# A change to a kernel

A Trainium2 kernel in Tile. Each change is traced through the code before it is run; then its result is given, and at the end why.

## The inputs

From the reference program:

~~~python
D_MODEL = 1024
BATCH = 1
SEQ = 256
DEPTH = 2
A_HEADS = 4
A_KEY_DIM = 128
A_VAL_DIM = 128
A_KEY_WIDTH = A_HEADS * A_KEY_DIM
A_WIDTH = A_HEADS * A_VAL_DIM
HGRN_CHUNK = 64
B_WIDTH = D_MODEL - A_WIDTH
B_BLOCKS = 8
B_BLOCK_DIM = B_WIDTH // B_BLOCKS
B_CONV = 4
RG_C = 8.0
C_HEADS = 16
C_HEAD_DIM = D_MODEL // C_HEADS
Q_BLOCK = 128
D_FF = 2816
FFN_CONV = 3
EPS = 1e-6
N_EVEN = (DEPTH + 1) // 2
N_ODD = DEPTH // 2
EVEN_SIZES = (A_KEY_WIDTH, A_KEY_WIDTH, A_WIDTH, A_WIDTH, B_WIDTH, B_WIDTH)
EVEN_IN = sum(EVEN_SIZES)
ODD_SIZES = (D_MODEL, D_MODEL, D_MODEL, C_HEADS)
ODD_IN = sum(ODD_SIZES)
N_MIXERS = 2
N_EVEN_2 = (DEPTH + 1) // 2
N_ODD_2 = DEPTH // 2
MLA_HEADS = 16
QK_NOPE = 64
QK_ROPE = 32
V_DIM = 64
Q_LORA = 384
KV_LORA = 256
MLA_IN = Q_LORA + KV_LORA + QK_ROPE
ROPE_THETA = 10000.0
NEG_INF = -1e30
S5_GROUP = 16
S5_GROUPS = D_MODEL // S5_GROUP
S5_STATE = 64
DT_MIN = 0.001
DT_MAX = 0.1
N_EXPERTS = 8
TOP_K = 2
D_FF_EXPERT = 3584
def setup_inputs(seed=0):
    out = dict(first_inputs(seed))
    for name, value in second_inputs(seed + 1).items():
        if name != "x":
            out[name + "_2"] = value
    return out
def setup_inputs(seed=0):
    import zlib
    import numpy as np
    out = dict(_drawn_inputs(seed))
    spreads = {}
    factors = {'hgrn_lb_logits': 4.924,
     'rg_ba': 8.0,
     'rg_bx': 8.0,
     'ffn_conv_b': 3.364,
     'mix_norm_2': 2.893,
     'mla_q_norm_2': 8.0,
     'mla_kv_norm_2': 5.224,
     's5_lambda_re_2': 64.0,
     's5_lambda_im_2': 26.824,
     's5_log_dt_2': 39.2,
     's5_b_re_2': 59.384,
     's5_b_im_2': 50.248,
     's5_c_re_2': 29.936,
     's5_c_im_2': 51.24,
     'ffn_norm_2': 3.825}
    for name, (base, spread) in spreads.items():
        noise = np.random.default_rng([zlib.crc32(name.encode()), seed]).standard_normal(out[name].shape)
        drawn = base * np.exp(spread * noise) if base else spread * noise
        out[name] = __import__('jax').numpy.asarray(drawn.astype(out[name].dtype))
    for name, factor in factors.items():
        out[name] = (out[name] * factor).astype(out[name].dtype)
    return out
~~~

## The kernel

This version passes the check below. Parts that the changes do not touch are left out, as marked.

~~~python
import math
from contextlib import ExitStack
import numpy as np
import concourse.bass as bass
import concourse.bacc as _bacc
import concourse.tile as tile
from concourse import mybir
from concourse.bass_utils import run_bass_kernel_spmd
F32 = mybir.dt.float32
F32R = mybir.dt.float32r
BF16 = mybir.dt.bfloat16
I32 = mybir.dt.int32
# ... lines 13 to 17 left out
P = 128
T = 256
D = 1024
KC = D // P
# ... lines 22 to 29 left out
SN = T // SL
HALF = P // 2
# ... lines 32 to 51 left out
        self.parts, self.at, self.n = [], {}, 0
# ... lines 53 to 55 left out
        self.at[name] = (self.n, a.shape[1])
# ... lines 57 to 60 left out
def _kpc(w, c):
    k, n = w.shape
    return np.ascontiguousarray(w.reshape(k // P, P, n // c, c).transpose(2, 1, 0, 3))
# ... lines 64 to 76 left out
def layout(I):
# ... lines 78 to 96 left out
    pk.add("foxb", fb)
# ... lines 98 to 133 left out
    o["w_ev"] = _kpc(np.concatenate(order, axis=1), 256)
# ... lines 135 to 138 left out
        o["w_fd%d" % l] = _rows(I["ffn_w_down"][l], 2)
    w = I["odd_w_in"][0]
    o["w_oqk"] = _pairs(w[:, :1024], w[:, 1024:2048])
    o["w_ov"] = _kpc(w[:, 2048:3072], 256)
    o["w_of"] = _kpc(w[:, 3072:], 16)[0]
# ... lines 144 to 150 stand in the diff
    )
    o["w_uqr"] = _kpc(w[:, :512], 512)[0]
    o["w_uqn"] = _kpc(w[:, 512:], 256)
    w = I["mla_w_ukv_2"][0].reshape(256, 16, 2, 64).transpose(0, 2, 1, 3).reshape(256, 2048)
    o["w_uk"] = _kpc(w[:, :1024], 256)
    o["w_uv"] = _kpc(w[:, 1024:], 512)
# ... lines 157 to 159 left out
    o["w_s5"] = _kpc(I["s5_w_in_2"][0], 256)
# ... lines 161 to 184 left out
        self.tiles, self.per = tiles, per
# ... lines 186 to 190 left out
class Normed:
    def __init__(self, net, gain):
        self.gain, self.rb, self.early = gain, None, 3
# ... lines 194 to 200 left out
class Net:
    def __init__(self, ctx, tc, i, out, pk_at, cst_at, dbg):
# ... lines 203 to 205 left out
        pool = lambda name, bufs, **k: ctx.enter_context(tc.tile_pool(name=name, bufs=bufs, **k))
# ... lines 207 to 212 left out
        self.whi = pool("whi", 4)
        self.wlo = pool("wlo", 4)
        self.ps_acc = pool("ps_acc", 4, space=PSUM)
        self.ps_g = pool("ps_g", 2, space=PSUM)
# ... lines 217 to 227 left out
        self.before = self.cp.tile([P, P], BF16, name="before")
# ... lines 229 to 251 left out
    def g(self, name, c=None):
        a, n = self.pk_at[name]
        return self.pkt[:, a : a + n] if c is None else self.pkt[:, a + c : a + c + 1]
    def nm(self, s):
        self.n += 1
        return "%s_%d" % (s, self.n)
    def tl(self, pool, tag, shape, dt=F32, bufs=None):
        return pool.tile(shape, dt, tag=tag, name=self.nm(tag), bufs=bufs)
    def dump(self, name, ap):
# ... lines 261 to 267 stand in the diff
        n = int(np.prod(shape[1:]))
        if raw is None:
            if self.lent and self.turn_no == len(self.raws) - 1:
                pool, tag, bufs = self.lent.pop(0)
            else:
                self.turn_no += 1
                pool, tag, bufs = self.raws[self.turn_no % len(self.raws)], "raw", None
            raw = self.tl(pool, tag, [P, n], bufs=bufs)
            flat = view
            if len(shape) == 3:
                flat = view.rearrange("p a b -> p (a b)")
            elif len(shape) == 4:
                flat = view.rearrange("p a b c -> p (a b c)")
            nc.sync.dma_start(raw, flat)
        pieces = min(d for d in range(1, shape[1] + 1) if shape[1] % d == 0 and n // d <= 1024)
        his, los = [], []
        m, per = n // pieces, shape[1] // pieces
        for q in range(pieces):
            src = raw[:, q * m : (q + 1) * m]
            if q in whole:
                his.append(src.rearrange("p (a b) -> p a b", a=per))
                los.append(None)
                continue
            hi = self.tl(self.whi, "hi", [P, m], F32R)
            lo = self.tl(self.wlo, "lo", [P, m], F32R)
            with ExitStack() as held:
                if self.hold:
                    for ins in self.hold.pop(0):
                        held.enter_context(self.tc.issue_after(ins))
                self.last_lo = self.split(hi, lo, src)
            for out, t in ((his, hi), (los, lo)):
                if len(shape) == 4:
                    t = t.rearrange("p (a b c) -> p a b c", a=per, b=shape[2])
                else:
                    t = t.rearrange("p (a b) -> p a b", a=per)
                out.append(t)
        return _Pieces(his, per), _Pieces(los, per)
    def mm3(self, out, a, b, start, stop):
        (ah, al), (bh, bl) = a, b
        self.mm(out, ah, bh, start, False)
        self.mm(out, ah, bl, False, False)
        self.mm(out, al, bh, False, stop)
    def fm_tile(self, w, x, ms, kc=KC, ps=None):
        if ps is None:
            ps = self.tl(self.ps_g, "g", [P, len(ms), T])
        for n, m in enumerate(ms):
            for k in range(kc):
                self.mm3(
                    ps[:, n, :],
                    (m(w[0], k), m(w[1], k)),
                    (x[0][:, k, :], x[1][:, k, :]),
                    k == 0,
                    k == kc - 1,
                )
        return ps
    def fm_tiles(self, ws, x, ms):
        pss = [self.tl(self.ps_g, "g", [P, len(ms), T]) for _ in ws]
        for k in range(KC):
            for w, ps in zip(ws, pss):
                for n, m in enumerate(ms):
                    self.mm3(
# ... lines 329 to 332 left out
                        k == KC - 1 and n == len(ms) - 1,
                    )
        return pss
    def split(self, hi, lo, src):
        self.last_hi = self.nc.scalar.activation(hi, src, AF.Copy)
# ... lines 338 to 341 left out
        hi = self.tl(pool, "xh", [P, n, T], F32R, bufs=1)
# ... lines 343 to 359 left out
    def rstd(self, sums, warm=False):
# ... lines 361 to 366 left out
        self.normed = [first.ins, last.ins]
# ... lines 368 to 370 left out
        self.nc.scalar.activation(d, after, AF.Abs_reciprocal_sqrt, bias=self.eps, scale=0.0)
    def column(self, row, pool=None):
        ps = self.tl(self.ps_m, "m", [P, 2])
# ... lines 374 to 378 left out
    def wide(self, row, n, rows=P):
        return row[:rows].rearrange("p (o t) -> p o t", o=1).to_broadcast([rows, n, T])
# ... lines 381 to 391 left out
    def order(self, inst, before):
        self.tc.add_manual_dep(
            inst.ins,
            before.ins.name,
# ... lines 396 to 398 left out
    def feed_split(self, h, c):
        nc = self.nc
        x = self.x[:, c, :]
        hi = nc.scalar.activation(h.hi[:, c, :], x, AF.Copy, scale=self.g(h.gain, c))
# ... lines 403 to 405 left out
        nc.vector.scalar_tensor_tensor(
            h.lo[:, c, :], x, self.g(h.gain, c), h.hi[:, c, :].bitcast(F32), op0=ALU.mult, op1=ALU.subtract
        )
    def feed_sum(self, h, c):
# ... lines 410 to 413 left out
        if c == KC - 1:
            h.rb = self.rstd(h.sums)
# ... lines 416 to 419 left out
    def postnorm_add(self, acc, gain, nxt):
        with self.tc.tile_pool(name="pn", bufs=4, reuse_waits="tile") as pn, self.tc.high_priority():
            return self.postnorm_add_(pn, acc, gain, nxt)
    def postnorm_add_(self, pn, acc, gain, nxt):
# ... lines 424 to 438 left out
        rb = self.rstd(sums, True)
# ... lines 440 to 466 left out
    def even_consts(self):
# ... lines 468 to 472 left out
        z, s, s2, sp = (self.tl(tmp, n, [P, 4]) for n in ("spz", "sps", "sp2", "sp"))
# ... lines 474 to 496 left out
    def even_mix(self, ev):
# ... lines 498 to 528 left out
        ps = [fm(0)]
# ... lines 530 to 540 left out
        after = self.tc.issue_after
        for t in range(2):
            qs = q_t[:, 2 * t : 2 * t + 2, :]
            late = normed(2 + t, qs)
# ... lines 545 to 549 left out
        nc.vector.tensor_copy(self.before, self.c("before"))
# ... lines 551 to 562 left out
        nc.scalar.activation(b, b, AF.Exp, scale=-1.0)
# ... lines 564 to 596 left out
        for hp in range(2):
            ps = self.tl(self.ps_acc, "acc", [P, 2, 2, P])
            for j in range(2):
                hd = 2 * hp + j
                for tt in range(2):
                    sl = slice(tt * P, (tt + 1) * P)
# ... lines 603 to 628 left out
        on = big([P, 2, 4, P])
# ... lines 630 to 673 left out
        oa = big()
# ... lines 675 to 708 left out
    def log1p(self, out, z, s, s2):
        nc = self.nc
        nc.vector.tensor_scalar(s, z, 2.0, None, op0=ALU.add)
        nc.vector.reciprocal(s, s)
        nc.vector.tensor_tensor(s, s, z, op=ALU.mult)
        nc.vector.tensor_tensor(s2, s, s, op=ALU.mult)
        nc.vector.tensor_scalar(out, s2, 2.0 / 15.0, 2.0 / 13.0, op0=ALU.mult, op1=ALU.add)
        for k in (11, 9, 7, 5, 3, 1):
            nc.vector.tensor_tensor(out, out, s2, op=ALU.mult)
            nc.vector.tensor_scalar(out, out, 2.0 / k, None, op0=ALU.add)
        nc.vector.tensor_tensor(out, out, s, op=ALU.mult)
    def ffn(self, h, w_up, w_down, act, side={}):
        i = self.i
        with self.tc.tile_pool(name="ff", bufs=2, reuse_waits="tile") as ff:
            early = self.tl(self.ps_acc, "acc", [P, 2, T]) if h.early > 3 else None
            acc = self.acc_banks()
            held = {}
            def downs(t):
                w = self.weights(i[w_down][t])
                self.down(acc, w, [held.pop(2 * t), held.pop(2 * t + 1)], t == 0, t == NFF // 2 - 1)
            ms = [lambda t, k, m=m: t[:, k, m, :] for m in range(2)]
            pss = []
            if h.early > 3:
                pss = self.fm_tiles([self.weights(i[w_up][j]) for j in range(2)], h, ms)
                pss.append(self.fm_tile(self.weights(i[w_up][2]), h, ms, ps=early))
            for j in range(NFF):
                ps = pss.pop(0) if pss else self.fm_tile(self.weights(i[w_up][j]), h, ms)
# ... lines 736 to 741 left out
                held[j] = (ah, al)
                if j in side:
                    with self.tc.issue_after(last.ins):
# ... lines 745 to 749 left out
    def conv_ffn(self, l, h, nxt, side={}):
        nc = self.nc
        def act(ff, j, ps):
            hr = self.tl(ff, "hr", [P, 2, T])
            nc.vector.tensor_tensor(hr, ps, self.wide(h.rb, 2), op=ALU.mult)
# ... lines 755 to 775 left out
    def swiglu(self, h, nxt, side={}):
        nc = self.nc
        def act(ff, j, ps):
            hr = self.tl(ff, "hr", [P, 2, T])
            nc.vector.tensor_tensor(hr, ps, self.wide(h.rb, 2), op=ALU.mult)
# ... lines 781 to 786 left out
    def plain_add(self, acc, nxt):
        with self.tc.high_priority():
# ... lines 789 to 796 left out
    def attend_probs(self, ap, qa, ka, kd, hd, f):
        nc = self.nc
        sc = self.tl(self.ps_acc, "acc", [P, 384])
        q, k = qa[:kd, hd, :], ka[:kd, hd, :]
# ... lines 801 to 814 left out
        nc.scalar.activation(p[:, 0:128], sc[:, 0:128], AF.Exp, bias=mx[:, 0:1], scale=sf[0], accum_out=sm[:, 0:1])
        nc.scalar.activation(p[:, 128:384], sc[:, 128:384], AF.Exp, bias=mx[:, 1:2], scale=sf[1], accum_out=sm[:, 1:2])
# ... lines 817 to 819 left out
        for t, sl in ((0, slice(0, 128)), (1, slice(128, 384))):
            nc.vector.tensor_scalar(p[:, sl], p[:, sl], sm[:, t : t + 1], None, op0=ALU.mult)
        return p
    def attend_values(self, ap, vt, j, po, ps):
        nc = self.nc
        pts = []
        for p in ps:
# ... lines 827 to 830 left out
            nc.scalar.activation(pts[-1], pt, AF.Copy)
# ... lines 832 to 840 left out
    def attend_pairs(self, ap, qa, ka, vt, kd, o, f=None):
        held = {}
        def step(j):
            if j < KC:
                held[j] = [self.attend_probs(ap, qa, ka, kd, hd, f) for hd in (2 * j, 2 * j + 1)]
            if j - 1 in held:
                po = self.tl(self.ps_g, "g", [P, T])
                self.attend_values(ap, vt, j - 1, po, held.pop(j - 1))
                self.split(o[0][:, j - 1, :], o[1][:, j - 1, :], po)
        return step
    def out_proj(self, acc, name, o, t):
        w = self.weights(self.i[name][t])
        self.down(acc, w, [tuple(a[:, k, :] for a in o) for k in (2 * t, 2 * t + 1)], t == 0, t == 3)
    def fox(self, h):
        nc = self.nc
        i = self.i
        with self.tc.tile_pool(name="fx", bufs=2, reuse_waits="tile") as ap:
            qa = self.tl(ap, "qa", [66, 16, T], bufs=1)
            ka = self.tl(ap, "ka", [66, 16, T], bufs=1)
            vt = self.tl(ap, "vt", [P, 2, D], bufs=1)
            nc.gpsimd.memset(qa[64:66], 1.0)
            nc.gpsimd.memset(ka[64:66], 1.0)
            w = self.weights(i["w_of"])
            fl = self.tl(self.ps_g, "g", [16, T])
            wv = self.weights(i["w_ov"][0])
            v0 = self.tl(self.ps_g, "g", [P, 2, 256])
            def values(ps, w, tt, k, start, stop):
                self.mm3(
                    ps[:, tt, :],
                    tuple(a[:, k, tt * P : (tt + 1) * P] for a in h),
                    tuple(a[:, k, :] for a in w),
# ... lines 872 to 874 left out
            for k in range(KC):
                self.mm3(fl, tuple(a[:, k, :] for a in w), tuple(a[:, k, :] for a in h), k == 0, k == KC - 1)
# ... lines 877 to 880 left out
            z = self.tl(ap, "fz", S, bufs=1)
            s1 = self.tl(ap, "fs1", S, bufs=1)
            s2 = self.tl(ap, "fs2", S, bufs=1)
            lp = self.tl(ap, "flp", S, bufs=1)
# ... lines 885 to 902 stand in the diff
                if t > 0:
                    w = self.weights(i["w_ov"][t])
                    pool, tag = (self.ps_acc, "acc") if t == 1 else (self.ps_g, "g")
                    ps = self.tl(pool, tag, [P, 2, 256])
                    for tt in range(2):
                        for k in range(KC):
                            values(ps, w, tt, k, k == 0, k == KC - 1)
                for tt in range(2):
                    nc.scalar.activation(vt[:, tt, t * 256 : (t + 1) * 256], ps[:, tt, :], AF.Copy, scale=rc[:, tt : tt + 1])
            o = self.xpair("att")
# ... lines 913 to 919 stand in the diff
                    nc.vector.tensor_tensor(ka[0:64, 2 * j + b, :], ps[r, 1, :], h.rb[r], op=ALU.mult)
                if j >= 1:
                    step(j - 1)
            step(KC - 1)
# ... lines 924 to 928 left out
    def rint_sub(self, out, v, t):
        nc = self.nc
        M = 12582912.0
        nc.vector.tensor_scalar(t, v, M, M, op0=ALU.add, op1=ALU.subtract)
        nc.vector.tensor_tensor(out, v, t, op=ALU.subtract)
    def turns(self, out, ang, shape, hi_terms=4, lo_terms=3):
        nc = self.nc
        mk = lambda n, dt=F32: self.tl(self.tmp, "tn" + n, shape, dt, bufs=1)
        hi, lo, v, t, f = mk("h"), mk("l"), mk("v"), mk("t"), mk("f")
        nc.vector.tensor_scalar(hi.bitcast(I32), ang.bitcast(I32), -4096, None, op0=ALU.bitwise_and)
        nc.vector.tensor_tensor(lo, ang, hi, op=ALU.subtract)
# ... lines 940 to 967 left out
    def rope_tables(self):
        nc = self.nc
        self.rope = []
        for f in range(2):
            ps = self.tl(self.ps_m, "m", [P, T])
            for t in range(2):
                rep = self.tl(self.tmp, "rrep", [P, 8, 16], bufs=1)
                nc.vector.tensor_copy(
                    rep,
                    self.angles[:, f, 16 * t : 16 * t + 16].rearrange("p (o r) -> p o r", o=1).to_broadcast([P, 8, 16]),
                )
                self.mm(ps[:, t * P : (t + 1) * P], rep.rearrange("p a b -> p (a b)"), self.ident, True, True)
# ... lines 980 to 986 stand in the diff
        t1 = self.tl(ap, tag, S)
        t2 = self.tl(ap, tag, S)
# ... lines 989 to 997 stand in the diff
        scale = 1.0 / math.sqrt(96.0)
        with self.tc.tile_pool(name="ml", bufs=2, reuse_waits="tile") as ap:
            qa = self.tl(ap, "qa", [96, 16, T], bufs=1)
            ka = self.tl(ap, "ka", [96, 16, T], bufs=1)
            vt = self.tl(ap, "vt", [P, 2, D], bufs=1)
            c = self.xpair("lat", 5)
            fs = []
            def lat(ps, m):
                q = m < 3
                if m in (0, 3):
                    fs.append(self.sums())
                sq = self.sq_tile()
                nc.scalar.activation(sq[:, 0, :], ps, AF.Square)
                self.mm(fs[-1], self.ones, sq[:, 0, :], m in (0, 3), m in (2, 4))
                g = self.g("qn", m) if q else self.g("kvn", m - 3)
                nc.scalar.activation(c[0][:, m, :], ps, AF.Copy, scale=g)
                nc.vector.scalar_tensor_tensor(
                    c[1][:, m, :], ps, g, c[0][:, m, :].bitcast(F32), op0=ALU.mult, op1=ALU.subtract
                )
                if m in (2, 4):
                    v = self.tl(ap, "lv", [P, T], bufs=1)
                    t = self.tl(ap, "lt", [P, T], bufs=1)
                    y = self.tl(ap, "ly%d" % m, [P, T], bufs=1)
                    nc.vector.tensor_tensor(t, h.rb, h.rb, op=ALU.mult)
                    nc.vector.scalar_tensor_tensor(v, fs[-1], 1.0 / (384 if q else 256), t, op0=ALU.mult, op1=ALU.mult)
                    nc.vector.tensor_scalar(v, v, EPS, None, op0=ALU.add)
                    nc.scalar.activation(y, v, AF.Abs_reciprocal_sqrt)
                    self.newton(y, v, t)
                    nc.vector.tensor_tensor(y, y, h.rb, op=ALU.mult)
                    fs[-1] = y
            pss = self.fm_tiles(
                [self.weights(i["w_mi"][t]) for t in range(2)],
                h,
                [lambda t, k, m=m: t[:, k, m * P : (m + 1) * P] for m in range(2)],
            )
# ... lines 1033 to 1050 stand in the diff
            nc.sync.dma_start(kd2, kro)
            for b in range(2):
                nc.sync.dma_start(
# ... lines 1054 to 1082 stand in the diff
                for tt in range(2):
                    ps = self.tl(self.ps_g, "g", [P, 512])
                    for k in range(2):
                        self.mm3(
                            ps,
                            tuple(a[:, k, tt * P : (tt + 1) * P] for a in ckv),
                            tuple(a[:, k, :] for a in w),
# ... lines 1090 to 1092 left out
                    nc.scalar.activation(vt[:, tt, n * 512 : (n + 1) * 512], ps, AF.Copy, scale=rkv[:, tt : tt + 1])
            o = self.xpair("att")
            step = self.attend_pairs(ap, qa, ka, vt, 96, o, rq)
            for t in range(4):
                wq = self.weights(i["w_uqn"][t])
                wk = self.weights(i["w_uk"][t])
                pq = self.fm_tile(wq, c, ms((0, 1)), 3)
                pk = self.fm_tile(wk, ckv, ms((0, 1)), 2)
                for m in range(2):
                    for b in range(2):
                        hd = 4 * t + 2 * m + b
                        r = slice(64 * b, 64 * b + 64)
                        nc.scalar.activation(qa[0:64, hd, :], pq[r, m, :], AF.Copy)
                        nc.vector.tensor_tensor(ka[0:64, hd, :], pk[r, m, :], fkv[r], op=ALU.mult)
# ... lines 1107 to 1115 left out
    def acc_exp(self, out, v, shape):
# ... lines 1117 to 1122 left out
        nc.vector.tensor_scalar(n, n, M, None, op0=ALU.subtract)
# ... lines 1124 to 1131 left out
    def cmul(self, outr, outi, ar, ai, br, bi, shape, pool, conj=False, im=None):
# ... lines 1133 to 1138 left out
        nc.vector.tensor_tensor(outr, t1, t2, op=ALU.add if conj else ALU.subtract)
# ... lines 1140 to 1143 left out
        im.tensor_tensor(outi, t3, t4, op=ALU.subtract if conj else ALU.add)
    def s5_coeffs(self):
# ... lines 1146 to 1172 left out
        nc.vector.tensor_scalar(am, a[:, 0, 0, :], 1.0, None, op0=ALU.subtract)
# ... lines 1174 to 1180 left out
        self.et = self.tc.dram_tile([8, P, 4, 2, P], F32, name="s5et")
        self.fd = self.tc.dram_tile([8, P, 2, 4, SL, 32], F32, name="s5fd")
    def s5_tables(self, pool, work):
# ... lines 1184 to 1197 left out
        def level(m, part, parts):
            n = 32 // parts
            js = slice(n * part, n * part + n)
            bc = lambda a: a[:, js].rearrange("p (j o) -> p j o", o=1).to_broadcast([P, n, m])
# ... lines 1202 to 1212 left out
        def small(*ms):
            for m in ms:
# ... lines 1215 to 1226 left out
    def s5_unit(self, pool, c):
# ... lines 1228 to 1231 left out
        co = lambda t, n: t[:, j].rearrange("p (j o) -> p j o", o=1).to_broadcast([P, 4, n])
        ap = lambda k, n: (co(self.apow[:, k, 0, :], n), co(self.apow[:, k, 1, :], n))
        fl = lambda t: t.rearrange("p j k h -> p j (k h)")
        halves = [slice(64 * b, 64 * b + 64) for b in range(2)]
        g = self.tl(pool, "gg", [P, 2, 4, SL, 16])
        gr, gi = g[:, 0], g[:, 1]
        self.cmul(
            gr[:, :, 3, :],
# ... lines 1240 to 1253 left out
        hr, hn = h[:, 0], h[:, 1]
# ... lines 1255 to 1280 left out
        ps = self.tl(self.ps_m, "m", [P, SL, 16])
# ... lines 1282 to 1300 left out
    def s5_units(self, pool, cs, steps=()):
        held = {}
# ... lines 1303 to 1311 left out
    def s5(self, h):
        nc = self.nc
        i = self.i
        with self.tc.tile_pool(name="s5", bufs=2, reuse_waits="tile") as sp:
# ... lines 1316 to 1320 left out
            nc.gpsimd.tensor_tensor(
                skip,
                self.g("s5d").rearrange("p (c o) -> p c o", o=1).to_broadcast(S),
                self.c("dmask").rearrange("p (c o) -> p c o", c=1).to_broadcast(S),
# ... lines 1325 to 1327 left out
            ms = [lambda t, k, m=m: t[:, k, m * P : (m + 1) * P] for m in range(2)]
            def project(t, ps):
                for m in range(2):
                    nc.vector.tensor_tensor(
                        u[:, 2 * t + m],
                        ps[:, m].rearrange("p (n s) -> p s n", s=SL),
                        h.rb.rearrange("p (n s) -> p s n", s=SL),
                        op=ALU.mult,
                    )
            def regroup(t):
                cs = slice(2 * t, 2 * t + 2)
                U = self.tl(sp, "U", [P, 2, 4, SN])
                with self.tc.issue_after(self.last_hi.ins):
                    for q in range(SL):
                        for j in range(4):
                            nc.scalar.activation(
                                U[32 * q : 32 * q + 32, :, j, :], u[32 * j : 32 * j + 32, cs, q, :], AF.Copy
                            )
                return U
            def inner(c, ks, first, last):
                if "W%d" % c not in pcs:
                    W = self.tl(sp, "W", [P, SL, P], bufs=4)
                    nc.gpsimd.tensor_tensor(
                        W.rearrange("p k (g o) -> p k g o", g=8),
                        self.kk[:, c].rearrange("p k (x o) -> p k x o", x=1).to_broadcast([P, SL, 8, 16]),
                        self.c("gmask").rearrange("p (x g o) -> p x g o", x=1, g=8).to_broadcast([P, SL, 8, 16]),
# ... lines 1354 to 1375 left out
            def recur(c, pe):
                js = slice(4 * c, 4 * c + 4)
                bc = lambda t: t[:, js].rearrange("p (o j) n -> p o j n", o=1).to_broadcast(S)
                cs, sn = bc(self.cosn), bc(self.sinn)
                ro = self.tl(sp, "ro", [P, 4, SN])
                nc.gpsimd.tensor_copy(ro, self.rho[:, js].rearrange("p (j o) -> p j o", o=1).to_broadcast([P, 4, SN]))
                nc.gpsimd.memset(ro[:, :, 0:1], 0.0)
# ... lines 1383 to 1387 left out
                for ri, op in ((0, ALU.add), (1, ALU.subtract)):
                    nc.vector.tensor_tensor(t1[:, ri, :, hi], t1[:, ri, :, hi], t2[:, ri, :, hi], op=op)
                    nc.vector.tensor_tensor_scan(
                        z[:, ri].rearrange("p j n -> p (j n)"),
                        ro.rearrange("p j n -> p (j n)"),
# ... lines 1393 to 1402 left out
                nc.vector.tensor_tensor(X[:, 0], t3[:, 0], t4[:, 0], op=ALU.subtract)
# ... lines 1404 to 1434 left out
            ws = [self.weights(i["w_s5"][t]) for t in range(2)]
            for t, ps in enumerate(self.fm_tiles(ws, h, ms)):
                project(t, ps)
            for t in range(2, 4):
                w = self.weights(i["w_s5"][t])
                Us[t - 2] = regroup(t - 2)
                project(t, self.fm_tile(w, h, ms))
# ... lines 1442 to 1444 left out
            for c in range(KC):
                with ExitStack() as held:
                    if last is not None:
                        held.enter_context(self.tc.issue_after(last.ins))
# ... lines 1449 to 1456 left out
                with self.tc.issue_after(last.ins):
# ... lines 1458 to 1465 left out
    def glu(self, gp, y):
        nc = self.nc
        rt = self.rt
        wr = self.tl(gp, "wr", [P, KC, 8])
        nc.gpsimd.dma_start(wr, self.i["w_rt"])
        gr = self.tl(gp, "gr", [P, D], bufs=1)
        nc.gpsimd.dma_start(gr, self.i["mgn"].to_broadcast([P, D]))
        gain = self.g("ffnn1").rearrange("p (k e) -> p k e", e=1).to_broadcast([P, KC, 8])
        nc.gpsimd.tensor_tensor(wr, wr, gain, op=ALU.mult)
        hh = self.tl(rt, "hth", [P, 2, D], F32R)
        hl = self.tl(rt, "htl", [P, 2, D], F32R)
        xo = self.x.rearrange("p (q a) t -> p q a t", a=2)
        lp = self.tl(self.ps_acc, "acc", [P, 2, 8])
        ss = self.tl(self.ps_m, "m", [P, 2])
        def token_major(p):
            ps = self.tl(self.ps_acc, "acc", [P, 2, 2, P])
            for t in range(2):
                for c in range(2):
                    nc.tensor.transpose(ps[:, t, c, :], self.x[:, 2 * p + c, t * P : (t + 1) * P], self.ident)
            sl = slice(2 * p * P, 2 * p * P + 2 * P)
# ... lines 1486 to 1497 stand in the diff
                self.mm(lp[:, t, :], x[:, t * P : (t + 1) * P], wr[:, j, :], j == 0 and t == 0, j == KC - 1 and t == 1)
            sq = self.tl(gp, "sq", [P, T], bufs=2)
            nc.scalar.activation(sq, x, AF.Square)
            for t in range(2):
# ... lines 1502 to 1506 left out
        ms = [lambda t, k, m=m: t[:, k, m, :] for m in range(2)]
        pss = self.fm_tiles([self.weights(self.i["w_gl"][j]) for j in range(2)], y, ms)
        for j in range(KC):
            ps = pss.pop(0) if pss else self.fm_tile(self.weights(self.i["w_gl"][j]), y, ms)
# ... lines 1511 to 1518 left out
        return self.route(gp, lp, ss, hh, hl, xo)
    def route(self, gp, lg, ss, hh, hl, xo):
# ... lines 1521 to 1524 left out
        eq, oh1, oh2, lg2 = mk("eq"), mk("o1"), mk("o2"), mk("l2")
        m, ix = mk("m", [P, 2, 2]), mk("ix", [P, 2, 1])
        io = self.c("iota")[:, 0:8].rearrange("p (t e) -> p t e", t=1).to_broadcast(S)
        def first(oh, src, n):
            nc.vector.tensor_reduce(m[:, :, n : n + 1], src, axis=AX.X, op=ALU.max)
            nc.vector.tensor_tensor(eq, src, m[:, :, n : n + 1].to_broadcast(S), op=ALU.is_lt)
            nc.vector.scalar_tensor_tensor(eq, eq, 8.0, io, op0=ALU.mult, op1=ALU.add)
            nc.vector.tensor_reduce(ix, eq, axis=AX.X, op=ALU.min)
            nc.vector.tensor_tensor(oh, io, ix.to_broadcast(S), op=ALU.is_equal)
        first(oh1, lg, 0)
        nc.vector.scalar_tensor_tensor(lg2, oh1, -3.0e38, lg, op0=ALU.mult, op1=ALU.add)
# ... lines 1536 to 1542 stand in the diff
        self.mm(ps[:, 2, :], self.onesb, selb[:, 1, :], False, False)
        self.mm(ps[:, 0, :], self.before, selb[:, 0, :], False, False)
        self.mm(ps[:, 1, :], self.before, selb[:, 1, :], False, False)
        self.mm(ps[:, 1, :], self.onesb, selb[:, 0, :], False, True)
        seats, rank = self.ranked(gp, mk, ps[:, 2, :])
        nc.vector.scalar_tensor_tensor(pos, ps[:, 0:2, :], 1.0, sel, op0=ALU.add, op1=ALU.mult)
        nc.vector.tensor_scalar(pos, pos, 1.0, None, op0=ALU.subtract)
# ... lines 1550 to 1555 stand in the diff
            self.seated(gp, seats, combp[:, :, :, 0], comb[:, :, :, 0])
            nc.vector.tensor_copy(combp[:, :, :, 1], comb[:, :, :, 1])
        return hh, hl, xo, posp, combp, (pos, comb, rank, who, most)
    def ranked(self, gp, mk, cnt):
        nc = self.nc
        S = [P, 8, 8]
        row = lambda t: t.rearrange("p (a e) -> p a e", a=1).to_broadcast(S)
        col = lambda t: t.rearrange("p (a e) -> p a e", e=1).to_broadcast(S)
# ... lines 1564 to 1572 left out
    def seated(self, gp, seats, out, src):
        S = [P, 2, 8, 8]
        t = self.tl(gp, "seat", S, bufs=1)
        self.nc.vector.tensor_tensor(
            t,
            seats.rearrange("p (o a) e -> p o a e", o=1).to_broadcast(S),
            src.rearrange("p t (o e) -> p t o e", o=1).to_broadcast(S),
# ... lines 1580 to 1582 left out
    def names(self, gp, mk, seats, cnt):
        nc = self.nc
        S = [P, 8, 8]
        row = lambda t: t.rearrange("p (a e) -> p a e", a=1).to_broadcast(S)
# ... lines 1587 to 1596 left out
        nc.vector.tensor_scalar(n2[:, :, 0], n2[:, :, 0], float(HALF), None, op0=ALU.subtract)
# ... lines 1598 to 1602 left out
    def gates(self, mk, S, ss, m, oh1, oh2):
# ... lines 1604 to 1606 left out
        nc.vector.tensor_tensor(g[:, :, 1:2], m[:, :, 1:2], m[:, :, 0:1], op=ALU.subtract)
        for t in range(2):
            nc.scalar.activation(g[:, t, 1:2], g[:, t, 1:2], AF.Exp, scale=rc[:, t : t + 1])
# ... lines 1610 to 1613 left out
        nc.vector.tensor_tensor(oh1, oh1, g[:, :, 0:1].to_broadcast(S), op=ALU.mult)
        nc.vector.tensor_tensor(oh2, oh2, g[:, :, 1:2].to_broadcast(S), op=ALU.mult)
        nc.vector.tensor_tensor(comb[:, :, :, 0], oh1, oh2, op=ALU.add)
        nc.vector.tensor_copy(comb[:, :, :, 1], rc.rearrange("p (t e) -> p t e", e=1).to_broadcast(S))
        return comb
    def expert_picks(self, mp, e0, pos, kinds):
# ... lines 1620 to 1623 left out
        for b, small in enumerate(kinds):
            at = pos[:, :, e0 + b : e0 + b + 1]
            if small:
                S = [P, 2, 2, HALF]
                out = pe[:, :, b, :].rearrange("p t (a j) -> p t a j", a=2)
                io = self.c("iota")[:, 0:HALF].rearrange("p (a b j) -> p a b j", a=1, b=1).to_broadcast(S)
                at = at.rearrange("p t (a b) -> p t a b", a=1).to_broadcast(S)
                xg.append(self.tl(mp, "xgs", [P, KC, P], F32R, bufs=2))
            else:
                S = [P, 2, P]
                out = pe[:, :, b, :]
                io = self.c("iota").rearrange("p (a j) -> p a j", a=1).to_broadcast(S)
                at = at.to_broadcast(S)
# ... lines 1637 to 1639 left out
    def expert_gather(self, picks, r, q):
        nc = self.nc
        pe, xg, kinds = picks
        for part, src in enumerate(r[:2]):
            ps = self.tl(self.ps_m, "m", [P, 2, 2, P])
            for c in range(2):
                cc = 2 * q + c
                for t in range(2):
                    self.mm(
                        ps[:, c, 0 : len(kinds)], src[:, t, cc * P : (cc + 1) * P], pe[:, t], t == 0, t == 1
                    )
            for e, small in enumerate(kinds):
                if small:
                    sl = slice(HALF * part, HALF * part + HALF)
                    dst, src_ = xg[e][:, 2 * q : 2 * q + 2, sl], ps[:, :, e, sl]
                else:
                    dst, src_ = xg[e][:, part, 2 * q : 2 * q + 2, :], ps[:, :, e, :]
                if part == 0:
                    nc.scalar.activation(dst, src_, AF.Copy)
                else:
                    nc.vector.tensor_copy(dst, src_)
    def expert_spread(self, mp, picks, e0, comb):
# ... lines 1662 to 1664 left out
        for e in range(len(picks[2])):
# ... lines 1666 to 1672 left out
            nc.scalar.activation(pet, ps[:, 0:2, :], AF.Copy)
# ... lines 1674 to 1682 left out
    def expert_ffn(self, mp, small, first, e, xg, gs, hooks, final):
        nc = self.nc
        i = self.i
        py = [self.tl(self.ps_g, "g", [P, 512]) for _ in range(2)]
        hts = {}
        def downs(c):
            ht = hts.pop(c)
            for q in range(2):
                w = self.weights(i["w_md"][e, 2 * c + q])
# ... lines 1692 to 1694 left out
                for kk, n in order:
                    f = 4 * c + 2 * q + kk
                    ws = tuple(a[:, kk, 512 * n : 512 * n + 512] for a in w)
                    if small:
                        self.mm_small(py[n], ht[:, 2 * q + kk, :], ws, f == 0, f == 27)
                    else:
                        self.mm3(py[n], tuple(a[:, 2 * q + kk, :] for a in ht), ws, f == 0, f == 27)
        after = self.tc.issue_after
        pend = None
        def turned(c, pt):
# ... lines 1705 to 1772 left out
    def expert_scatter(self, mp, y, pet, xo, ss=None):
# ... lines 1774 to 1784 left out
    def experts(self, mp, r, out):
        nc = self.nc
        xo = r[2]
# ... lines 1788 to 1816 left out
    def leftover(self, mp, r, out):
        nc = self.nc
        xo = r[2]
# ... lines 1820 to 1825 left out
        nc.vector.tensor_scalar(base, base, float(P), None, op0=ALU.add)
# ... lines 1827 to 1854 left out
def mixers(n, tc, upto):
# ... lines 1856 to 1872 left out
    with tc.tile_pool(name="s5p", bufs=1, reuse_waits="tile") as sp:
# ... lines 1874 to 1881 left out
    with tc.tile_pool(name="s5t", bufs=2, reuse_waits="tile") as st:
        with tc.tile_pool(name="s5p", bufs=1, reuse_waits="tile") as sp:
# ... lines 1884 to 1888 left out
def dense(ctx, n, tc, upto):
# ... lines 1890 to 1894 left out
    n.rt = ctx.enter_context(tc.tile_pool(name="rt", bufs=1, side="right", reuse_waits="tile"))
    n.tmp = n.rt
    rm = ctx.enter_context(tc.tile_pool(name="rawm", bufs=RAWS, side="right", reuse_waits="tile"))
    n.ry = ctx.enter_context(tc.tile_pool(name="ry", bufs=1, side="right", reuse_waits="tile"))
    with tc.tile_pool(name="gl", bufs=2, reuse_waits="tile") as gp:
# ... lines 1900 to 1911 left out
def kernel(**I):
    I = {k: np.asarray(v) for k, v in I.items()}
    arrays, pk_at, cst_at = layout(I)
    nc = _bacc.Bacc("TRN2", target_bir_lowering=False, num_devices=1)
    ins = {
# ... lines 1917 to 1925 left out
~~~

## The check

Each version is built for the chip and then run in the instruction-level simulator with its race detector on. The run must end, and the outputs must be finite and agree with the reference within bounds. A version can fail by a data race, a semaphore race, a deadlock, NaN or inf, wrong values, a read of memory that it has not written, or a refusal by the build. The simulator fills memory that was never written with NaN and refuses most reads of bytes that still belong to an earlier tile. Tile gives a tile its slot at its first write; tiles of one tag take their slots in the order in which the code first writes them, while other ready work may be reordered; a deadlock over slots is found when the kernel is built. The race detector takes semaphore waits and drains, with what follows from them, as order. Queue order serves between TensorE's matmuls and transposes, except in the row-tile case below; on another engine it does not order a compute instruction's write after an earlier compute instruction's read, whatever the distance. It also counts as data races, when nothing orders them, two engines on one PSUM bank and 32-partition quadrant, reads included; two matmuls from different row tiles of one tiling mode into one bank and quadrant; and two Pool instructions in which different Q7 cores both read or both write the same 16 partitions, the cores being counted from each operand's start partition. A wait on an engine's compute instruction covers its earlier compute instructions. Most reads of SBUF or PSUM bytes last written under another tensor's name are refused, padding included.

## Change 1, to the kernel above

~~~diff
--- before.py
+++ after.py
@@ -144,7 +144,8 @@
     o["w_oo"] = _rows(I["odd_w_out"][0], 2)
     w = I["mla_w_in_2"][0]
     o["w_mi"] = _kpc(w[:, :512], 256)
-    o["w_mi2"] = _kpc(w[:, 512:], 160)[0]
+    o["w_mi2"] = _kpc(w[:, 512:640], P)[0]
+    o["w_mi3"] = _kpc(w[:, 640:], 32)[0]
     w = I["mla_w_uq_2"][0].reshape(384, 16, 96)
     w = np.concatenate(
         [w[:, :, 64:80].reshape(384, 256), w[:, :, 80:].reshape(384, 256), w[:, :, :64].reshape(384, 1024)], axis=1
@@ -261,7 +262,8 @@
         if name in self.dbg:
             self.nc.sync.dma_start(self.dbg[name], ap)
     def mm(self, out, lhsT, rhs, start, stop):
-        return self.nc.tensor.matmul(out, lhsT, rhs, start=start, stop=stop)
+        self.last_mm = self.nc.tensor.matmul(out, lhsT, rhs, start=start, stop=stop)
+        return self.last_mm
     def weights(self, view, raw=None, whole=()):
         nc = self.nc
         shape = list(view.shape)
@@ -885,18 +887,19 @@
             one = self.tl(ap, "fone", S, bufs=1)
             cc = self.tl(ap, "fcc", [16, 2, T], bufs=1)
             nc.gpsimd.memset(one, 1.0)
-            nc.vector.tensor_tensor(f, fl, h.rb[:16], op=ALU.mult)
-            nc.vector.tensor_scalar(f, f, self.g("foxb")[:16], None, op0=ALU.add)
-            nc.vector.scalar_tensor_tensor(z, f, -1.0, f, op0=ALU.mult, op1=ALU.min)
-            nc.scalar.activation(z, z, AF.Exp)
-            self.log1p(lp, z, s1, s2)
-            nc.vector.scalar_tensor_tensor(f, f, 0.0, lp, op0=ALU.min, op1=ALU.subtract)
-            nc.vector.tensor_tensor_scan(cc[:, 0, :], one, f, 0.0, op0=ALU.mult, op1=ALU.add)
-            nc.vector.tensor_scalar(cc[:, 1, :], cc[:, 0, :], -1.0, None, op0=ALU.mult)
-            cd = self.tc.dram_tile([16, 2, T], F32, name="foxc")
-            nc.sync.dma_start(cd, cc)
-            nc.sync.dma_start(qa[64:65], cd[:, 0, :].rearrange("(o h) t -> o h t", o=1))
-            nc.sync.dma_start(ka[65:66], cd[:, 1, :].rearrange("(o h) t -> o h t", o=1))
+            with self.tc.high_priority():
+                nc.vector.tensor_tensor(f, fl, h.rb[:16], op=ALU.mult)
+                nc.vector.tensor_scalar(f, f, self.g("foxb")[:16], None, op0=ALU.add)
+                nc.vector.scalar_tensor_tensor(z, f, -1.0, f, op0=ALU.mult, op1=ALU.min)
+                nc.scalar.activation(z, z, AF.Exp)
+                self.log1p(lp, z, s1, s2)
+                nc.vector.scalar_tensor_tensor(f, f, 0.0, lp, op0=ALU.min, op1=ALU.subtract)
+                nc.vector.tensor_tensor_scan(cc[:, 0, :], one, f, 0.0, op0=ALU.mult, op1=ALU.add)
+                nc.vector.tensor_scalar(cc[:, 1, :], cc[:, 0, :], -1.0, None, op0=ALU.mult)
+                cd = self.tc.dram_tile([16, 2, T], F32, name="foxc")
+                nc.sync.dma_start(cd, cc)
+                nc.sync.dma_start(qa[64:65], cd[:, 0, :].rearrange("(o h) t -> o h t", o=1))
+                nc.sync.dma_start(ka[65:66], cd[:, 1, :].rearrange("(o h) t -> o h t", o=1))
             rc = self.column(h.rb)
             for t in range(4):
                 ps = v0
@@ -913,7 +916,10 @@
             step = self.attend_pairs(ap, qa, ka, vt, 66, o)
             for j in range(KC):
                 w = self.weights(i["w_oqk"][j])
-                ps = self.fm_tile(w, h, [lambda t, k, m=m: t[:, k, m, :] for m in range(2)])
+                with ExitStack() as held:
+                    if j == 2:
+                        held.enter_context(self.tc.issue_after(self.last_mm.ins))
+                    ps = self.fm_tile(w, h, [lambda t, k, m=m: t[:, k, m, :] for m in range(2)])
                 for b in range(2):
                     r = slice(64 * b, 64 * b + 64)
                     nc.vector.scalar_tensor_tensor(qa[0:64, 2 * j + b, :], ps[r, 0, :], 0.125, h.rb[r], op0=ALU.mult, op1=ALU.mult)
@@ -980,7 +986,7 @@
             tab = self.act.tile([P, T], F32, name="rope%d" % f, bufs=1)
             nc.vector.tensor_copy(tab, ps)
             self.rope.append(tab)
-    def rotate(self, ap, tag, n, rows, a, b, oa, ob):
+    def rotate(self, ap, tag, n, rows, a, b, oa, ob, then=None):
         nc = self.nc
         S = [rows, n, T]
         sn, cs = (self.wide(t, n, rows) for t in self.rope)
@@ -989,9 +995,13 @@
         nc.vector.tensor_tensor(t1, a, cs, op=ALU.mult)
         nc.vector.tensor_tensor(t2, b, sn, op=ALU.mult)
         nc.vector.tensor_tensor(oa, t1, t2, op=ALU.subtract)
+        if then:
+            then(0)
         nc.vector.tensor_tensor(t1, b, cs, op=ALU.mult)
         nc.vector.tensor_tensor(t2, a, sn, op=ALU.mult)
         nc.vector.tensor_tensor(ob, t1, t2, op=ALU.add)
+        if then:
+            then(1)
     def mla(self, h):
         nc = self.nc
         i = self.i
@@ -1033,18 +1043,29 @@
             for t, ps in enumerate(pss):
                 for m in range(2):
                     lat(ps[:, m, :], 2 * t + m)
-            w = self.weights(i["w_mi2"])
-            ps = self.fm_tile(w, h, [lambda t, k: t[:, k, 0:P]])
-            lat(ps[:, 0, :], 4)
+            w = self.weights(i["w_mi3"])
             kp = self.tl(self.ps_g, "g", [32, T])
             for k in range(KC):
-                self.mm3(kp, tuple(a[:, k, P:160] for a in w), tuple(a[:, k, :] for a in h), k == 0, k == KC - 1)
+                self.mm3(kp, tuple(a[:, k, :] for a in w), tuple(a[:, k, :] for a in h), k == 0, k == KC - 1)
+            wr = self.weights(i["w_uqr"])
+            ms = lambda r: [lambda t, k, m=m: t[:, k, m * P : (m + 1) * P] for m in r]
+            pa = self.fm_tile(wr, c, ms((0, 1)), 3)
+            pb = self.fm_tile(wr, c, ms((2, 3)), 3)
             kps = self.tl(ap, "kps", [32, T], bufs=1)
             nc.vector.tensor_tensor(kps, kp, h.rb[:32], op=ALU.mult)
             kd1 = self.tc.dram_tile([32, T], F32, name="kpe1")
             nc.sync.dma_start(kd1, kps)
             kab = self.tl(ap, "kab", [16, 2, T], bufs=1)
             nc.sync.dma_start(kab, kd1.rearrange("(b r) t -> r b t", b=2))
+            ab = self.tl(ap, "cg", [P, 2, 2, T])
+            ro = self.tl(ap, "cg", [P, 2, 2, T])
+            qd = [self.tc.dram_tile([P, 2, T], F32, name="qpe%d" % b) for b in range(2)]
+            with self.tc.high_priority():
+                nc.scalar.activation(ab[:, 0], pa, AF.Copy)
+                nc.scalar.activation(ab[:, 1], pb, AF.Copy)
+                self.rotate(
+                    ap, "cgt", 2, P, ab[:, 0], ab[:, 1], ro[:, 0], ro[:, 1], lambda b: nc.sync.dma_start(qd[b], ro[:, b])
+                )
             kro = self.tl(ap, "kro", [16, 2, T], bufs=1)
             self.rotate(ap, "rt", 1, 16, kab[:, 0:1, :], kab[:, 1:2, :], kro[:, 0:1, :], kro[:, 1:2, :])
             kd2 = self.tc.dram_tile([16, 2, T], F32, name="kpe2")
@@ -1054,29 +1075,20 @@
                     ka[64 + 16 * b : 80 + 16 * b],
                     kd2[:, b, :].rearrange("r (o t) -> r o t", o=1).to_broadcast([16, 16, T]),
                 )
+            for b in range(2):
+                for a in range(2):
+                    nc.sync.dma_start(
+                        qa[64 + 16 * b : 80 + 16 * b, 8 * a : 8 * a + 8, :],
+                        qd[b][:, a, :].rearrange("(h r) t -> r h t", r=16),
+                    )
+            ps = self.fm_tile(self.weights(i["w_mi2"]), h, [lambda t, k: t[:, k, :]])
+            lat(ps[:, 0, :], 4)
             fq, fkv = fs
             rkv = self.column(fkv)
             rq = self.column(fq)
             nc.vector.tensor_scalar(rq, rq, scale, None, op0=ALU.mult)
-            w = self.weights(i["w_uqr"])
-            ms = lambda r: [lambda t, k, m=m: t[:, k, m * P : (m + 1) * P] for m in r]
-            pa = self.fm_tile(w, c, ms((0, 1)), 3)
-            pb = self.fm_tile(w, c, ms((2, 3)), 3)
-            ab = self.tl(ap, "cg", [P, 2, 2, T])
-            nc.scalar.activation(ab[:, 0], pa, AF.Copy)
-            nc.scalar.activation(ab[:, 1], pb, AF.Copy)
-            ro = self.tl(ap, "cg", [P, 2, 2, T])
-            self.rotate(ap, "cgt", 2, P, ab[:, 0], ab[:, 1], ro[:, 0], ro[:, 1])
             d = self.tl(self.tmp, "rsd", [P, 1])
             nc.scalar.activation(d, rq[:, 0:1], AF.Exp, scale=0.0)
-            qd = self.tc.dram_tile([P, 2, 2, T], F32, name="qpe")
-            nc.sync.dma_start(qd, ro)
-            for b in range(2):
-                for a in range(2):
-                    nc.sync.dma_start(
-                        qa[64 + 16 * b : 80 + 16 * b, 8 * a : 8 * a + 8, :],
-                        qd[:, b, a, :].rearrange("(h r) t -> r h t", r=16),
-                    )
             ckv = tuple(t[:, 3:5, :] for t in c)
             for n in range(2):
                 w = self.weights(i["w_uv"][n])
@@ -1486,12 +1498,17 @@
             ps = ps.rearrange("p t c k -> p t (c k)")
             nc.scalar.activation(xo[:, p], ps, AF.Copy)
             hn = self.tl(gp, "hn", [P, 2, 2 * P], bufs=2)
-            eng = nc.gpsimd if p == 3 else nc.vector
-            eng.tensor_tensor(
-                hn, xo[:, p], gr[:, sl].rearrange("p (o k) -> p o k", o=1).to_broadcast([P, 2, 2 * P]), op=ALU.mult
-            )
-            self.turned = nc.scalar.activation(hh[:, :, sl], hn, AF.Copy)
-            eng.tensor_tensor(hl[:, :, sl], hn, hh[:, :, sl].bitcast(F32), op=ALU.subtract)
+            def high():
+                gains = gr[:, sl].rearrange("p (o k) -> p o k", o=1).to_broadcast([P, 2, 2 * P])
+                nc.vector.tensor_tensor(hn, xo[:, p], gains, op=ALU.mult)
+                self.turned = nc.scalar.activation(hh[:, :, sl], hn, AF.Copy)
+            def low():
+                nc.vector.tensor_tensor(hl[:, :, sl], hn, hh[:, :, sl].bitcast(F32), op=ALU.subtract)
+            if p < 3:
+                high()
+                low()
+            else:
+                self.late = high, low
         def summed(j):
             x = self.x[:, j, :]
             for t in range(2):
@@ -1536,7 +1553,9 @@
         first(oh2, lg2, 1)
         sel, selb = mk("sl"), self.tl(mp, "rtsb", S, BF16)
         nc.vector.tensor_tensor(selb, oh1, oh2, op=ALU.add)
-        nc.vector.tensor_tensor(sel, oh1, oh2, op=ALU.add)
+        chosen = nc.vector.tensor_tensor(sel, oh1, oh2, op=ALU.add)
+        with self.tc.issue_after(chosen.ins):
+            self.late[0]()
         pos = mk("ps")
         ps = self.tl(self.ps_g, "g", [P, 3, 8])
         self.mm(ps[:, 2, :], self.onesb, selb[:, 0, :], True, False)
@@ -1550,6 +1569,7 @@
         posp = mk("pp")
         self.routed = self.seated(gp, seats, posp, pos)
         with self.tc.issue_after(self.routed.ins):
+            self.late[1]()
             who, most = self.names(gp, mk, seats, ps[:, 2, :])
             comb = self.gates(mk, S, ss, m, oh1, oh2)
             combp = mk("cp", [P, 2, 8, 2])
~~~

### Trace

1. The hunks, in diff order.
   - `layout`: `w_mi2` becomes columns 512:640 in one 128-wide block; new `w_mi3` holds columns 640:672.
   - `mm`: keeps the instruction in `self.last_mm` and returns it.
   - `fox`: the gate chain, the `foxc` DRAM tile and three DMAs go under `high_priority`.
   - `fox` loop: at j == 2 the `fm_tile` matmuls (PSUM tag "g") are issued after `last_mm`.
   - `rotate`: new optional callback `then`, called after `oa` and after `ob`.
   - `mla`: new order `kp`, `w_uqr` products, rotations, `w_mi2` and `lat(…, 4)`; DRAM `qpe` split into `qpe0` and `qpe1`.
   - `token_major`: for p == 3 the `hn`, `hh`, `hl` work becomes closures in `self.late`, with `hn` and `hl` on VectorE instead of GpSimd.
   - `route`: runs `late[0]` after `chosen` and `late[1]` after `self.routed`.

2. Weight shapes. MLA_IN = 384 + 256 + 32 = 672. `_kpc(w[:, 512:640], P)[0]` is [128, 8, 128] and `_kpc(w[:, 640:], 32)[0]` is [128, 8, 32]. In `weights`, n is 1024 and 256, so one piece each. `t[:, k, :]` has 128 columns for `lat` and 32 for `kp` of [32, T]. Column 640 was column 128 of the old 160-wide block, so `P:160` and the new tensor name the same numbers. How the input table is declared is left out; the printed `arrays, pk_at, cst_at = layout(I)` carries the new key beside the others.

3. Could the extra `weights` call break the raw rotation or the `hold` list? Pieces before: `w_mi2` n = 1280 gives 2, `w_uqr` n = 1536 over 3 rows gives 3, total 5. Now 1 + 3 + 1 = 5, so a list popped once per piece keeps its count. The raw turn advances by one more. The pool is picked with `self.turn_no % len(self.raws)` and, outside the `lent` branch, each DMA goes through a new tile of tag "raw", so the slot waits follow the tiles. What the `raws` and `lent` entries are is left out.

4. The `whi`/`wlo` slots (4 each). `w_mi` holds 2 + 2, then `w_mi3` 1, `w_uqr` 3, `w_mi2` 1. `w_mi3` and `w_uqr` fill all four. The `w_mi2` piece waits for the `kp` matmuls, which need only `w_mi3` and `h`. No reader of `w_mi3` waits for `w_mi2`. Closed.

5. The two "g" slots. First writes: pss0, pss1, kp, pa, pb, `w_mi2` product. pb needs kp or pa released, and kp's reader `nc.vector.tensor_tensor(kps, kp, h.rb[:32], …)` stands after the pb call in the code. Is this a cycle? kps needs kp, `h.rb` and its own one-buffer tag, none of them behind pb. It is ready work on another engine and can be placed before pb. The sixth tile can follow pa's copy into `ab[:, 0]`, and `ab` is the first tile of "cg", with two slots. No cycle, even with the copies at high priority.

6. Order of data in `lat`. The `w_uqr` products use kc = 3 and read `c[…][:, 0..2, :]`, written by lat 0, 1 and 2 inside the `pss` loop. lat(3) appends a sum and starts its group; lat(4) now comes later and stops it with `m in (2, 4)`. Could a matmul between them clear the bits of that bank? The Trainium skill's PSUM page says that `first_mm` clears the whole bank on the quadrants written. The matmuls between write kp, pa, pb and the `w_mi2` product in "g" banks; two live tiles do not share a bank. The printed lines allocate no further sum or "m" tile between them, since `self.column(fkv)` stands after lat(4). `fs[-1]` is still the second entry, and `fq, fkv = fs` follows lat(4).

7. Rotation and DRAM tiles. `then(0)` issues `dma_start(qd[0], ro[:, 0])` after `oa`, when `ro[:, 0]` is fully written, [P, 2, T] on both sides. The second half then writes t1, t2 and `ro[:, 1]`, never `ro[:, 0]`. `then(1)` follows `ob`. Readers take `qd[b][:, a, :]`, [128, T] seen as [16, 8, T], against eight heads of `qa`; old `qd[:, b, a, :]` held `ro[:, b, a]`, the same data. The skill's DMA page says one queue does not order a DMA that reads behind one that writes; the waits come from Tile through the DRAM tile's accesses. The source view steps partitions only on the DRAM side.

8. Tags in `ap`. "cg" has ab and ro, "cgt" t1 and t2, and the second `rotate` uses "rt". `ms` is defined before its uses, the later `w_uqn` loop included. "lv" and "lt" are rewritten at m = 4 only, after their m = 2 uses. `h` is read longer, but `xpair("att")` is still asked for after the `w_mi2` product.

9. `fox`. Every tile in the chain is written first inside it or by the memset of `one`; priority changes choice among ready work, not the data edges. At j = 2, `last_mm` is a matmul traced at j = 1 or in `step(0)`. step(0) needs heads 0 and 1, written from the j = 0 product, and the `foxc` rows. None waits for the j = 2 product, so the PE edge points backwards. Closed.

10. The late closures. `p`, `sl` and `hn` are locals of the call token_major(3), so no later call rebinds them. `hn` has two slots: p = 3 waits for p = 1's readers, traced before. `gr` is in `gp`, which is passed to `route` and still open. Is `xo[:, 3]` changed before `high` reads it? It aliases `self.x` chunks 6 and 7, the last pair; the printed part of `route` before `chosen` writes only `m`, `eq`, `ix`, `oh1`, `lg2`, `oh2` and `selb`. Some lines of `glu` are left out.

11. Who reads `hh` and `hl` columns 768:1024? `expert_gather`, through `r[:2]`, after `route` returns; both closures are traced by then, low included. VectorE operands are [128, 2, 256] in SBUF from partition 0, so no quadrant mismatch.

12. Could the issue edges close a loop? `chosen` needs oh1 and oh2, which come from the logits in `lp`, made from `x` and `wr`, not from `hh`. `routed` needs counts and `pos`, not `hl`. The closure's ScalarE instruction gets no edge, only its data wait on `hn`. A use of `self.turned` in the left-out part of `glu` would see the p = 2 instruction, an earlier one, which cannot point forward.

13. Weighing. No step leaves a fault. The riskiest new access is the late read of `hn` and `xo[:, 3]` with its writes to `hh` and `hl`, closed by `self.late[0]()` and `self.late[1]()` being traced before `return hh, hl, …`. Next is pb's wait for a "g" slot, closed by kps, kp's reader, being independent of pb. What remains is the left-out code around `raws`, `hold` and `turned`. The forecast is that the version passes.

Verdict before the run: it passes the check (chance of passing: 88 in 100).

### Result

The version passed the check.

## Why change 1 passed

A near version deadlocked:

~~~text
DeadlockException: Deadlock detected!
Tile hi_1326_8760 (needed by I-8762, InstActivation from kernel.py::338) is waiting for a slot of tag 'hi' of pool 'whi' (bufs=4); all of that tag's slots are held by hi_1316_8717, hi_1318_8721, hi_1322_8752, hi_1324_8756.
Tile raw_1361_8941 (needed by I-8942, InstDMACopy from kernel.py::282) is waiting for a slot of tag 'raw' of pool 'raw' (bufs=3); all of that tag's slots are held by raw_1321_8750, raw_1349_8895, raw_1354_8917.
Tile g_1339_8841 (needed by I-8842, InstMatmult from kernel.py::264) is waiting for a slot of tag 'g' of pool 'ps_g' (bufs=2); all of that tag's slots are held by g_1328_8764, g_1329_8783.
[cut]
~~~

From that version to this one:

~~~diff
--- before.py
+++ after.py
@@ -145,5 +145,6 @@
     w = I["mla_w_in_2"][0]
     o["w_mi"] = _kpc(w[:, :512], 256)
-    o["w_mi2"] = _kpc(w[:, 512:], 160)[0]
+    o["w_mi2"] = _kpc(w[:, 512:640], P)[0]
+    o["w_mi3"] = _kpc(w[:, 640:], 32)[0]
     w = I["mla_w_uq_2"][0].reshape(384, 16, 96)
     w = np.concatenate(
@@ -1043,8 +1044,8 @@
                 for m in range(2):
                     lat(ps[:, m, :], 2 * t + m)
-            w = self.weights(i["w_mi2"])
+            w = self.weights(i["w_mi3"])
             kp = self.tl(self.ps_g, "g", [32, T])
             for k in range(KC):
-                self.mm3(kp, tuple(a[:, k, P:160] for a in w), tuple(a[:, k, :] for a in h), k == 0, k == KC - 1)
+                self.mm3(kp, tuple(a[:, k, :] for a in w), tuple(a[:, k, :] for a in h), k == 0, k == KC - 1)
             wr = self.weights(i["w_uqr"])
             ms = lambda r: [lambda t, k, m=m: t[:, k, m * P : (m + 1) * P] for m in r]
@@ -1081,5 +1082,5 @@
                         qd[b][:, a, :].rearrange("(h r) t -> r h t", r=16),
                     )
-            ps = self.fm_tile(w, h, [lambda t, k: t[:, k, 0:P]])
+            ps = self.fm_tile(self.weights(i["w_mi2"]), h, [lambda t, k: t[:, k, :]])
             lat(ps[:, 0, :], 4)
             fq, fkv = fs
~~~

The easiest place to break was the split-weight slots in `mla`: pools `whi` and `wlo` have 4 each, and the `w_uqr` products now come between `kp` and the last latent product. `w_mi3` has n = 8 × 32 = 256, so one piece. `w_uqr` has n = 3 × 512 = 1536, so three. That fills 4. The one piece of `w_mi2`, fetched only in `ps = self.fm_tile(self.weights(i["w_mi2"]), h, …)`, takes the slot that the `kp` matmuls release.

The near version kept the 160-wide block: n = 1280, two pieces, read by `kp` and again by the late `fm_tile(w, h, … 0:P)`. With three pieces of `w_uqr` that is 5 against `bufs=4`. In its message `hi_1326` is likely the third `w_uqr` piece; `hi_1316` and `hi_1318` are likely the two old pieces. `g_1339` is likely the late product, waiting for slots of `g_1328` and `g_1329`, likely pa and pb. These need the third piece, which needs the late product to finish: a cycle. The deciding rule, from the code's pool sizes and the message, is that a slot stays held until its tile's last reader. The build stopped there, so nothing reached a chip.

The trace in hindsight. The forecast was right. Step 4 decided it: it counted 1 + 3 = 4 and saw that no later reader holds `w_mi3`. Recounting finds one false sentence, in step 9: not every tile in the `fox` chain is written first inside it or by the memset of `one`. `fl` is written by the matmuls before it, and `qa` and `ka` first by their own memsets; the data edges order these too, so its conclusion stands. Step 5's claim that the kps read can precede pb fits the near message, where likely pa and pb hold both "g" slots, so `kp` had been released. The pass settles, for the check, the doubts over `raws`, `hold` and the slots. Steps 2, 3 and 10 rested partly on left-out lines (input declaration, `raws`/`lent` entries, parts of `glu`), and step 12's remark on `self.turned` was conditional on unseen code.

To carry over. When a new product is moved between two uses of one split weight, count the pieces of every weight live across it against the pool's `bufs`, and check whether the older weight's last reader itself waits for the new product.
